# A change to a kernel

A Trainium2 kernel in raw Bass for eight cores. Each change is traced through the code before it is run; then its result is given, and at the end why.

## The inputs

From the reference program:

~~~python
D_MODEL = 1024
BATCH = 32
SEQ = 2048
DEPTH = 2
DEC_BATCH = 16
DEC_SEQ = 32
D_MIX = D_MODEL
W_A = D_MIX // 2
W_B = D_MIX - W_A
H_A = 8
DH_A = W_A // H_A
A_CHUNK = 128
CONV_K = 31
CONV_STATE = CONV_K - 1
D_IN = 3 * W_A + 3 * W_B
ALPHA = (2 * DEPTH) ** 0.25
BETA = (8 * DEPTH) ** -0.25
LN_EPS = 1e-5
def setup_inputs(seed: int = 0) -> dict:
    key = jax.random.key(seed)
    ks = jax.random.split(key, 16)
    f32 = jnp.float32
    nrm = lambda k, s: jax.random.normal(k, s, dtype=f32)
    return {
        "x_prompt": nrm(ks[0], (BATCH, SEQ, D_MODEL)),
        "x_sample": nrm(ks[1], (DEC_BATCH, DEC_SEQ, D_MODEL)),
        "cache_conv": 0.5 * nrm(ks[2], (DEPTH, DEC_BATCH, CONV_STATE, W_B)),
        "w_in": nrm(ks[3], (DEPTH, D_MODEL, D_IN)) * D_MODEL ** -0.5,
        "a_ln_g": 1.0 + 0.02 * nrm(ks[4], (DEPTH, W_A)),
        "a_ln_b": 0.02 * nrm(ks[5], (DEPTH, W_A)),
        "a_ws": nrm(ks[6], (DEPTH, H_A, A_CHUNK, A_CHUNK)) * (0.5 * A_CHUNK ** -0.5),
        "a_bias": 1.0 + 0.02 * nrm(ks[7], (DEPTH, H_A, A_CHUNK)),
        "b_conv_w": nrm(ks[8], (DEPTH, CONV_K, W_B)) * CONV_K ** -0.5,
        "b_conv_b": 0.02 * nrm(ks[9], (DEPTH, W_B)),
        "b_ln_g": 1.0 + 0.02 * nrm(ks[10], (DEPTH, W_B)),
        "b_ln_b": 0.02 * nrm(ks[11], (DEPTH, W_B)),
        "w_out": nrm(ks[12], (DEPTH, D_MIX, D_MODEL)) * (D_MIX ** -0.5 * BETA),
        "post_ln_g": 1.0 + 0.02 * nrm(ks[13], (DEPTH, D_MODEL)),
        "post_ln_b": 0.02 * nrm(ks[14], (DEPTH, D_MODEL)),
    }
~~~

## The kernel

This version passes the check below. Parts that the changes do not touch are left out, as marked.

~~~python
import contextlib
import numpy as np
import concourse.bass as bass
import concourse.mybir as mybir
from concourse.bass_utils import run_bass_kernel_spmd
F32 = mybir.dt.float32
BF16 = mybir.dt.bfloat16
I32 = mybir.dt.int32
AF = mybir.ActivationFunctionType
ALU = mybir.AluOpType
NCORES = 8
D = 1024
DEPTH = 2
SEQ = 2048
DEC_SEQ = 32
WA = 512
CONV_K = 31
HIST = 30
ALPHA = float((2 * DEPTH) ** 0.25)
LN_EPS = 1e-5
TT = 512
NBANK = 8
WBLOCKS = {"bg": 2048, "bv": 1536, "gb": 2560, "v": 512, "u": 0, "ga": 1024, "o0": 0, "o1": 512}
WNAMES = list(WBLOCKS)
class Unit:
    def __init__(self, n, layer, tile, first, last, sample, nj, pt, row0, segs, seqs):
        self.n, self.layer, self.tile = n, layer, tile
        self.first, self.last, self.sample = first, last, sample
        self.nj, self.pt, self.row0, self.segs, self.seqs = nj, pt, row0, segs, seqs
        self.T = sum(k for _, k in segs)
class Ring:
    def __init__(self, size):
        self.size, self.uses, self.at, self.emptied = size, [], {}, {"A": 0, "D": 0}
    def add(self, key, eng):
        self.emptied[eng] += 1
        self.at[key] = len(self.uses)
        self.uses.append((eng, self.emptied[eng]))
    def buf(self, key):
        return self.at[key] % self.size
    def full(self, key):
        return self.at[key] + 1
    def empty(self, key):
        return self.uses[self.at[key]][1]
    def before(self, key):
        i = self.at[key] - self.size
        return self.uses[i] if i >= 0 else None
def build_nc(n_seq=4, seq_len=SEQ, n_samp=2):
    assert seq_len % TT == 0
    nc = bass.Bass("TRN2", target_bir_lowering=False)
    dr = lambda name, shape, dt=F32, kind="ExternalInput": nc.dram_tensor(name, shape, dt, kind=kind).ap()
    tiles_per_seq = seq_len // TT
    n_tiles = n_seq * tiles_per_seq
    NS = n_samp * DEC_SEQ
    NTOK = n_tiles * TT + NS
    xp = dr("xp", [n_tiles * TT, D])
    xs = dr("xs", [NS, D])
    xpT = dr("xpT", [n_tiles, 128, 8, TT])
    xsT = dr("xsT", [128, 8, NS])
    cch = dr("cch", [128, DEPTH, 4, n_samp, HIST])
    wb = dr("wb", [DEPTH, 8, 128, 8, 512])
# ... lines 61 to 77 left out
    units = []
# ... lines 79 to 86 left out
    NU = len(units)
    LU = NU // DEPTH
    J, SB, CV = [0], [0], [0]
    CH = [[0] for _ in range(4)]
    for un in units:
        J.append(J[-1] + un.nj)
        SB.append(SB[-1] + 16 * 16)
        CV.append(CV[-1] + (len(un.segs) if un.last else 0))
        for j in range(4):
            CH[j].append(CH[j][-1] + (1 if j < un.nj else 0))
    LASTS = [0]
    for un in units:
        LASTS.append(LASTS[-1] + int(un.last))
    pb = Ring(NBANK)
    def ring_out(p):
        for i in range(2 * p.nj):
            pb.add((p.n, "out", i), "D")
    def ring_sample(un):
        n = un.n
        for kind, cnt in [("bg", 4), ("bv", 4), ("gb", 4), ("v", un.nj), ("u", 4), ("ga", 4)]:
            for m in range(cnt):
                pb.add((n, kind, m), "D" if kind == "bv" else "A")
        ring_out(units[n - 1])
        for kind, cnt in [("conv", 4), ("sgu", 4)]:
            for m in range(cnt):
                pb.add((n, kind, m), "D" if kind == "sgu" else "A")
        pb.add((n, "mean", 0), "A")
        pb.add((n, "sq", 0), "D")
    for un in units:
# ... lines 116 to 119 left out
        for m in range(4):
            pb.add((n, "bg", m), "A")
        for m in range(4):
            pb.add((n, "bv", m), "D")
        for m in range(4):
            pb.add((n, "gb", m), "A")
        if n:
            ring_out(units[n - 1])
            for m in range(4):
                pb.add((n, "conv", m), "A")
        for j in range(un.nj):
            pb.add((n, "v", j), "A")
        if n:
            pb.add((n, "mean", 0), "A")
            pb.add((n, "sq", 0), "D")
        for m in range(4):
            pb.add((n, "u", m), "A")
        if n == 0:
            for l in range(DEPTH):
                pb.add(("bt", l), "D")
        for m in range(4):
            pb.add((n, "ga", m), "A")
        if n == 0:
            for m in range(4):
                pb.add((n, "conv", m), "A")
            pb.add((n, "mean", 0), "A")
            pb.add((n, "sq", 0), "D")
        for m in range(4):
            pb.add((n, "sgu", m), "D")
    ring_out(units[-1])
    es = contextlib.ExitStack()
    with es:
        sb = lambda name, shape, dt=F32: es.enter_context(nc.sbuf_tensor(name, shape, dt))
        sem = lambda name: es.enter_context(nc.semaphore("s_" + name))
        s_grp = sem("grp")
        s_ev = {"A": sem("ev_act"), "D": sem("ev_dve")}
        s_tril = sem("tril")
        s_cw = sem("cw")
        s_vec = sem("vec")
        s_cch = sem("cch")
        s_bt0 = sem("bt0")
        s_avb = sem("avb")
        s_pg = sem("pg")
        s_wm = sem("wm")
        s_wmts = sem("wmts")
        s_set = sem("set")
        s_mh = sem("mh")
        s_trb = sem("trb")
        s_wst = sem("wst")
        s_wmk = sem("wmk")
        s_vbb = sem("vbb")
        s_w = {b: sem("w_" + b) for b in WNAMES}
        s_xT = [sem(f"xT{i}") for i in range(2)]
        s_xTt = [sem(f"xTt{i}") for i in range(2)]
        s_xload = [sem(f"xload{i}") for i in range(4)]
        s_xst = [sem(f"xst{i}") for i in range(4)]
        s_xbst = [sem(f"xbst{i}") for i in range(4)]
        s_avl = sem("avl")
        s_hist = sem("hist")
        s_sb = sem("sb")
        s_al = sem("al")
        s_ocs = sem("ocs")
        s_ovs = sem("ovs")
        s_bn = sem("bn")
        s_mv = sem("mv")
        s_veps = sem("veps")
        s_vrs = sem("vrs")
        s_vsh = sem("vsh")
# ... lines 188 to 198 left out
        s_ps = sem("ps")
        s_wb = sem("wb")
        s_xo = sem("xo")
        W = {b: sb("w_" + b, [128, 8, 512], BF16) for b in WNAMES}
        xT = [sb(f"xT{i}", [128, 8, TT], BF16) for i in range(2)]
        yT = sb("yT", [128, 8, TT], BF16)
        xres = [sb(f"xres{i}", [128, D]) for i in range(4)]
        tmpa = [sb(f"tmpa{i}", [128, TT]) for i in range(4)]
# ... lines 207 to 210 left out
        sgb = sb("sgb", [128, 4, TT])
        cT = sb("cT", [128, 4, TT])
        cbf = sb("cbf", [128, 4, TT], BF16)
        csq = sb("csq", [128, 4, TT], BF16)
        mean_sb = sb("mean_sb", [128, TT])
        rstd_b = sb("rstd_b", [128, TT])
# ... lines 217 to 227 left out
        sm4 = sb("sm4", [128, 4])
        Wst = sb("Wst", [128, 16, 8, 32], BF16)
        wTt = sb("wTt", [128, DEPTH, 16, 8])
        WmT = [sb(f"WmT{l}", [128, 8, 128], BF16) for l in range(DEPTH)]
        WmTs = [sb(f"WmTs{l}", [64, 2, 8, 32], BF16) for l in range(DEPTH)]
        Bt = [sb(f"Bt{l}", [128, 4, 128]) for l in range(DEPTH)]
        pg = sb("pg", [128, D])
        pbb = sb("pbb", [128, D])
        cvec = sb("cvec", [128, DEPTH, 4, 4])
        trilb = sb("trilb", [128, 128], BF16)
        i32m = sb("i32m", [128, 32])
        onesb = sb("onesb", [128, 128], BF16)
        agc, cbc, bgc, bbc = (lambda l, m: cvec[:, l, 0, m:m + 1]), (lambda l, m: cvec[:, l, 1, m:m + 1]), \
            (lambda l, m: cvec[:, l, 2, m:m + 1]), (lambda l, m: cvec[:, l, 3, m:m + 1])
        tril_f = mean_sb[:, 0:128]
        avb_f = [cT[:, l, :] for l in range(DEPTH)]
        vbb = [csq[:, l, :] for l in range(DEPTH)]
        junk = nt_a[:].bitcast(BF16).rearrange("p (b t) -> p b t", t=TT)
        half = lambda t, h: t[:, 2 * h:2 * h + 2, :].rearrange("p m t -> p (m t)").bitcast(F32)
        tmpd = [half(cbf, 0), half(cbf, 1), half(csq, 0), half(csq, 1)]
        ostage, avg_s, avb_s = tTt[0:NS, 0, :], tTt[0:NS, 1, :], tTt[0:NS, 2, :]
        vnx = vn[:, 1:3, :].rearrange("p b t -> p (b t)").bitcast(F32)
        def b_tanh(un, m):
            return rstd_b[:, 64 * m:64 * m + un.T] if un.sample else tmpa[m][:, 0:un.T]
        def b_gb(un, m):
            return rstd_b[:, 256 + 64 * m:256 + 64 * m + un.T] if un.sample else sgb[:, m, 0:un.T]
        def b_v(un, j):
            return mean_sb[:un.pt, :] if un.sample else tmpa[j][:un.pt, :]
        def b_u(un, m):
            return vnx[:, 64 * m:64 * m + un.T] if un.sample else tTt[:, m, 0:un.T]
        def b_ga(un, m):
            return vnx[:, 256 + 64 * m:256 + 64 * m + un.T] if un.sample else tmpa[m][:, 0:un.T]
        def b_sgu(un, m):
            return tmpd[m][:, 64:64 + un.T] if un.sample else tmpd[m][:, 0:un.T]
        banks = [es.enter_context(nc.psum_tensor(f"pb{i}", [128, 512], F32)) for i in range(NBANK)]
        bank = lambda key: banks[pb.buf(key)]
        def views(un):
            if un.sample:
                return a2T[:, :, 0:128].rearrange("p m (s c) -> p m s c", c=64), Sb
            return a2T[:, :, :].unsqueeze(2), Sb
        def xT_ready(n):
            if n < LU:
                return s_xT[n % 2], 16 * (n // 2 + 1)
            return s_xTt[n % 2], 16 * len([i for i in range(LU, n + 1) if i % 2 == n % 2])
        def pe_free(e, key):
            if pb.before(key):
                eng, c = pb.before(key)
                e.wait_ge(s_ev[eng], c)
        def pe_in_block(e, un, kind):
            x = xT[un.n % 2]
            if un.n % LU == 0:
                e.wait_ge(s_w[kind], 16 * (un.layer + 1))
            for m in range(4):
                key = (un.n, kind, m)
                pe_free(e, key)
                for k in range(8):
                    ins = e.matmul(bank(key)[:, 0:un.T], lhsT=W[kind][:, k, 128 * m:128 * m + 128], rhs=x[:, k, 0:un.T],
                                   start=(k == 0), stop=(k == 7))
                ins.then_inc(s_grp, 1)
        def pe_v(e, un):
            x = xT[un.n % 2]
            if un.n % LU == 0:
                e.wait_ge(s_w["v"], 16 * (un.layer + 1))
            for j in range(un.nj):
                key = (un.n, "v", j)
                pe_free(e, key)
                for k in range(8):
                    ins = e.matmul(bank(key)[:un.pt, :], lhsT=x[:, k, 128 * j:128 * j + un.pt], rhs=W["v"][:, k, :],
                                   start=(k == 0), stop=(k == 7))
                ins.then_inc(s_grp, 1)
        def pe_conv(e, un):
            a2v, Sv = views(un)
            if un.n % LU == 0:
                e.wait_ge(s_wst, un.layer + 1)
            e.wait_ge(s_sb, SB[un.n + 1])
            for m in range(4):
                key = (un.n, "conv", m)
                pe_free(e, key)
                for mm in range(8):
                    for g in range(4):
                        out = bank(key)[32 * g:32 * g + 32, 0:un.T]
                        if un.sample:
                            out = out.rearrange("p (s c) -> p s c", c=DEC_SEQ)
                            rhs = Sv[:, 4 * m + g, 4 * mm:4 * mm + 64 * len(un.segs)].rearrange(
                                "p (s c) -> p s c", c=64)[:, :, 0:DEC_SEQ]
                        else:
                            rhs = Sv[:, 4 * m + g, 4 * mm:4 * mm + un.T]
                        ins = e.matmul(out, lhsT=Wst[:, 4 * m + g, mm, :], rhs=rhs, start=(mm == 0), stop=(mm == 7),
                                       tile_position=(0, 32 * g))
                ins.then_inc(s_grp, 1)
        def pe_stats(e, un):
            for kind, src in [("mean", cbf), ("sq", csq)]:
                key = (un.n, kind, 0)
                pe_free(e, key)
                e.wait_ge(s_ev["A"], pb.empty((un.n, "conv", 3)))
                for m in range(4):
                    ins = e.matmul(bank(key)[:, 0:un.T], lhsT=onesb[:], rhs=src[:, m, 0:un.T], start=(m == 0), stop=(m == 3))
                ins.then_inc(s_grp, 1)
        def pe_bias(e):
            for l in range(DEPTH):
                key = ("bt", l)
                pe_free(e, key)
                e.wait_ge(s_wmk, l + 1)
                e.wait_ge(s_vbb, l + 1)
                for m in range(4):
                    for hh in range(2):
                        h = 2 * m + hh
                        ins = e.matmul(bank(key)[64 * hh:64 * hh + 64, 128 * m:128 * m + 128], lhsT=vbb[l][:, 64 * h:64 * h + 64],
                                       rhs=WmT[l][:, h, :], start=True, stop=True, tile_position=(0, 64 * hh))
                ins.then_inc(s_grp, 1)
        def pe_sgu(e, un):
            l = un.layer
            if un.sample and l == 0:
                e.wait_ge(s_wmts, 16 * 2 * DEPTH)
            e.wait_ge(s_vn, J[un.n + 1])
            for m in range(4):
                key = (un.n, "sgu", m)
                pe_free(e, key)
                if un.sample:
                    for s, (c0, w) in enumerate(un.segs):
                        for hh in range(2):
                            h = 2 * m + hh
                            ins = e.matmul(bank(key)[64 * hh:64 * hh + 64, c0:c0 + w], lhsT=vn[0:64, 0, 64 * h:64 * h + 64],
                                           rhs=WmTs[l][0:64, s, h, 0:w], start=True, stop=True, tile_position=(0, 64 * hh))
                else:
                    for j in range(un.nj):
                        for hh in range(2):
                            h = 2 * m + hh
                            ins = e.matmul(bank(key)[64 * hh:64 * hh + 64, 128 * j:128 * j + 128],
                                           lhsT=vn[:, j, 64 * h:64 * h + 64], rhs=WmT[l][:, h, :], start=True, stop=True,
                                           tile_position=(0, 64 * hh))
                ins.then_inc(s_grp, 1)
        def pe_out(e, un):
            if un.n % LU == 0:
                e.wait_ge(s_w["o0"], 16 * (un.layer + 1))
                e.wait_ge(s_w["o1"], 16 * (un.layer + 1))
            e.wait_ge(s_ya, 4 * un.n + 4)
            e.wait_ge(s_yb, 4 * un.n + 4)
            for j in range(un.nj):
                for n2 in range(2):
                    key = (un.n, "out", 2 * j + n2)
                    pe_free(e, key)
                    for k in range(8):
                        ins = e.matmul(bank(key)[:un.pt, :], lhsT=yT[:, k, 128 * j:128 * j + un.pt],
                                       rhs=W["o0" if n2 == 0 else "o1"][:, k, :], start=(k == 0), stop=(k == 7))
                    ins.then_inc(s_grp, 1)
        def pe_program(e):
            e.wait_ge(s_set, 4)
            for un in units:
                n = un.n
                e.wait_ge(*xT_ready(n))
                pe_in_block(e, un, "bg")
                pe_in_block(e, un, "bv")
                pe_in_block(e, un, "gb")
                if un.sample:
                    pe_v(e, un)
                    pe_in_block(e, un, "u")
                    pe_in_block(e, un, "ga")
                    pe_out(e, units[n - 1])
                    pe_conv(e, un)
                    pe_sgu(e, un)
                    pe_stats(e, un)
                    continue
                if n:
                    pe_out(e, units[n - 1])
                    pe_conv(e, un)
                    pe_v(e, un)
                    pe_stats(e, un)
                    pe_in_block(e, un, "u")
                    pe_in_block(e, un, "ga")
                else:
                    pe_v(e, un)
                    pe_in_block(e, un, "u")
                    pe_bias(e)
                    pe_in_block(e, un, "ga")
                    pe_conv(e, un)
                    pe_stats(e, un)
                pe_sgu(e, un)
            pe_out(e, units[-1])
        def act_cs(e, un):
            n, l, T = un.n, un.layer, un.T
            for m in range(4):
                e.wait_ge(s_cn, 8 * n + 2 * m + 2)
                e.activation(out=cT[:, m, 0:T], in_=cT[:, m, 0:T], func=AF.Silu, scale=bgc(l, m),
                             bias=bbc(l, m)).then_inc(s_cs, 1)
        def act_out(e, un):
            n, PT = un.n, un.pt
            for j in range(un.nj):
                for n2 in range(2):
                    key = (n, "out", 2 * j + n2)
                    e.wait_ge(s_ev["D"], pb.empty(key))
                    if J[n] + j:
                        e.wait_ge(s_sq, 2 * (J[n] + j) + n2 - 1)
                    e.activation(out=junk[:PT, n2, :], in_=xres[j][:PT, 512 * n2:512 * n2 + 512], func=AF.Square,
                                 accum_out=pst[:PT, j, 1, n2:n2 + 1]).then_inc(s_sq, 1)
        def act_bg(e, un):
            n, T = un.n, un.T
            for m in range(4):
                key = (n, "bg", m)
                e.wait_ge(s_grp, pb.full(key))
                if un.sample:
                    e.wait_ge(s_cn, 8 * n)
                elif n:
                    e.wait_ge(s_um, 4 * (n - 1) + m + 1)
                e.activation(out=b_tanh(un, m), in_=bank(key)[:, 0:T], func=AF.Tanh, scale=0.5).then_inc(s_ev["A"], 1)
        def act_gb(e, un):
            n, T = un.n, un.T
            if n and not un.sample:
                e.wait_ge(s_yb, 4 * n)
            for m in range(4):
                key = (n, "gb", m)
                e.wait_ge(s_grp, pb.full(key))
                e.activation(out=b_gb(un, m), in_=bank(key)[:, 0:T], func=AF.Silu).then_inc(s_ev["A"], 1)
        def act_conv(e, un):
            n, l, T = un.n, un.layer, un.T
            if n:
                e.wait_ge(s_ya, 4 * n)
                e.wait_ge(s_yb, 4 * n)
            else:
                e.wait_ge(s_vec, 16)
                e.wait_ge(s_grp, pb.full(("bt", DEPTH - 1)))
            for m in range(4):
                key = (n, "conv", m)
                e.wait_ge(s_grp, pb.full(key))
                e.activation(out=cT[:, m, 0:T], in_=bank(key)[:, 0:T], func=AF.Identity, bias=cbc(l, m), scale=1.0)
                e.activation(out=csq[:, m, 0:T], in_=bank(key)[:, 0:T], func=AF.Square, bias=cbc(l, m), scale=1.0)
                e.activation(out=cbf[:, m, 0:T], in_=bank(key)[:, 0:T], func=AF.Identity, bias=cbc(l, m),
                             scale=1.0).then_inc(s_ev["A"], 1)
        def act_mean(e, un):
            n, T = un.n, un.T
            key = (n, "mean", 0)
            e.wait_ge(s_grp, pb.full(key))
            if n:
                e.wait_ge(s_sq, 2 * J[n])
            e.copy(out=mean_sb[:, 0:T], in_=bank(key)[:, 0:T])
            e.activation(out=nt_a[:, 0:T], in_=bank(key)[:, 0:T], func=AF.Square).then_inc(s_ev["A"], 1)
        def act_v(e, un):
            n, PT = un.n, un.pt
            e.wait_ge(s_ev["D"], pb.empty((n, "bv", 3)))
            for j in range(un.nj):
                key = (n, "v", j)
                e.wait_ge(s_grp, pb.full(key))
                e.activation(out=b_v(un, j), in_=bank(key)[:PT, :], func=AF.Gelu).then_inc(s_ev["A"], 1)
        def act_u(e, un):
            n, T = un.n, un.T
            if n and units[n - 1].sample:
                e.wait_ge(s_ovs, 16 * (un.layer + 1))
            for m in range(4):
                key = (n, "u", m)
                e.wait_ge(s_grp, pb.full(key))
                e.activation(out=b_u(un, m), in_=bank(key)[:, 0:T], func=AF.Gelu).then_inc(s_ev["A"], 1)
        def act_vn(e, un):
            n, l, PT = un.n, un.layer, un.pt
            e.wait_ge(s_vsh, n + 1)
            for j in range(un.nj):
                e.activation(out=vn[:PT, j, :], in_=b_v(un, j), func=AF.Identity, scale=sm1[:PT, j:j + 1],
                             bias=sm4[:PT, j:j + 1]).then_inc(s_vn, 1)
        def act_nav(e, un):
            PT = un.pt
            e.wait_ge(s_ya, 4 * un.n)
            e.activation(out=ostage, in_=b_v(un, 0), func=AF.Identity, scale=sm1[:PT, 0:1],
                         bias=sm4[:PT, 0:1]).then_inc(s_vf, 1)
            e.wait_ge(s_vf, un.layer + 1)
        def act_ga(e, un):
            n, T = un.n, un.T
            e.wait_ge(s_vn, J[n + 1])
            for m in range(4):
                key = (n, "ga", m)
                e.wait_ge(s_grp, pb.full(key))
                e.activation(out=b_ga(un, m), in_=bank(key)[:, 0:T], func=AF.Silu).then_inc(s_ev["A"], 1)
        def act_unit(e, un):
# ... lines 499 to 501 left out
            if un.sample:
# ... lines 503 to 507 left out
                act_out(e, units[n - 1])
                act_conv(e, un)
                act_nav(e, un)
                act_mean(e, un)
                act_cs(e, un)
                return
            if n:
                act_out(e, units[n - 1])
                act_conv(e, un)
                act_v(e, un)
                act_mean(e, un)
                act_u(e, un)
                act_vn(e, un)
                act_ga(e, un)
            else:
                act_v(e, un)
                act_u(e, un)
                act_vn(e, un)
                act_ga(e, un)
                act_conv(e, un)
                act_mean(e, un)
            if n + 1 == NU or not units[n + 1].sample:
                act_cs(e, un)
        def act_program(e):
            for un in units:
                act_unit(e, un)
            act_out(e, units[-1])
        def dve_wst(e, l):
            e.scalar_tensor_tensor(
                out=Wst[:].rearrange("p g m c -> p (g m) c"),
                in0=wTt[:, l].rearrange("p g m -> p (g m)").unsqueeze(2).broadcast_to([128, 128, 32]), scalar=0.5,
                in1=i32m[:].unsqueeze(1).broadcast_to([128, 128, 32]), op0=ALU.mult, op1=ALU.mult).then_inc(s_wst, 1)
        def dve_prologue(e):
            e.memset(onesb[:], 1.0 / 512.0).then_inc(s_set, 1)
            e.memset(a2T[:], 0.0).then_inc(s_set, 1)
            e.memset(WmTs[0][:], 0.0).then_inc(s_set, 1)
            e.memset(WmTs[1][:], 0.0).then_inc(s_set, 1)
            e.wait_ge(s_cw, 16 * 2)
            dve_wst(e, 0)
            e.wait_ge(s_tril, 16)
            e.tensor_copy(out=trilb[:], in_=tril_f).then_inc(s_trb, 1)
        def dve_bias_operands(e):
            e.wait_ge(s_trb, 1)
            e.wait_ge(s_avb, 16 * DEPTH)
            for l in range(DEPTH):
                e.tensor_copy(out=vbb[l], in_=avb_f[l]).then_inc(s_vbb, 1)
            e.wait_ge(s_wm, 16 * DEPTH)
            for l in range(DEPTH):
                e.tensor_tensor(out=WmT[l][:], in0=WmT[l][:], in1=trilb[:].unsqueeze(1).broadcast_to([128, 8, 128]),
                                op=ALU.mult).then_inc(s_wmk, 1)
        def dve_bias(e):
            for l in range(DEPTH):
                key = ("bt", l)
                e.wait_ge(s_bt0, 16 * 2 * DEPTH)
                e.wait_ge(s_grp, pb.full(key))
                e.tensor_tensor(out=Bt[l][:], in0=bank(key)[:, :].rearrange("p (m q) -> p m q", q=128), in1=Bt[l][:],
                                op=ALU.add).then_inc(s_ev["D"], 1)
            e.wait_ge(s_ev["D"], pb.empty(("bt", DEPTH - 1)))
        def dve_yb(e, un):
            n, T = un.n, un.T
            for m in range(4):
                e.wait_ge(s_cs, 4 * n + m + 1)
                e.tensor_tensor(out=yT[:, 4 + m, 0:T], in0=cT[:, m, 0:T], in1=b_gb(un, m), op=ALU.mult).then_inc(s_yb, 1)
        def dve_norm(e, un, j):
            n, PT = un.n, un.pt
            xr = xres[j]
            e.wait_ge(s_ps, J[n] + j + 1)
            e.scalar_tensor_tensor(out=xr[:PT, :], in0=xr[:PT, :], scalar=psc[:PT, j, 0:1], in1=pg[:PT, :],
                                   op0=ALU.subtract, op1=ALU.mult).then_inc(s_wb, 1)
            e.wait_ge(s_wb, J[n] + j + 1)
            e.scalar_tensor_tensor(out=xr[:PT, :], in0=xr[:PT, :], scalar=prs[:PT, j:j + 1], in1=pbb[:PT, :],
                                   op0=ALU.mult, op1=ALU.add).then_inc(s_xo, 1)
        def dve_out(e, un):
            n, PT = un.n, un.pt
            for j in range(un.nj):
                for n2 in range(2):
                    key = (n, "out", 2 * j + n2)
                    e.wait_ge(s_grp, pb.full(key))
                    if n2 == 0:
                        e.wait_ge(s_xload[j], 16 * CH[j][n + 1])
# ... lines 588 to 590 left out
                if j == 0 and n % LU == 0:
                    e.wait_ge(s_pg, 16 * 2 * (un.layer + 1))
                if j:
                    dve_norm(e, un, j - 1)
            dve_norm(e, un, un.nj - 1)
        def dve_nav(e, un):
            l = un.layer
            e.wait_ge(s_avl, 16 * 2 * (l + 1))
            e.wait_ge(s_vf, l + 1)
            e.tensor_tensor(out=ostage, in0=ostage, in1=avg_s, op=ALU.mult).then_inc(s_vfd, 1)
            e.wait_ge(s_vfd, 2 * l + 1)
            e.tensor_tensor(out=ostage, in0=ostage, in1=avb_s, op=ALU.add).then_inc(s_vfd, 1)
        def dve_bv(e, un):
# ... lines 604 to 608 left out
            for m in range(4):
                key = (n, "bv", m)
                e.wait_ge(s_ev["A"], pb.empty((n, "bg", m)))
                e.wait_ge(s_grp, pb.full(key))
                for s, (c0, w) in enumerate(segs):
                    ins = e.scalar_tensor_tensor(out=a2v[:, m, s, HIST:HIST + w], in0=b_tanh(un, m)[:, c0:c0 + w], scalar=1.0,
# ... lines 615 to 620 left out
        def dve_rstd(e, un):
            n, T = un.n, un.T
            key = (n, "sq", 0)
            e.wait_ge(s_ev["A"], pb.empty((n, "mean", 0)))
            e.wait_ge(s_grp, pb.full(key))
            e.scalar_tensor_tensor(out=nt_a[:, 0:T], in0=bank(key)[:, 0:T], scalar=LN_EPS, in1=nt_a[:, 0:T],
                                   op0=ALU.add, op1=ALU.subtract).then_inc(s_ev["D"], 1)
            x, y = nt_a[:, 0:T], rstd_b[:, 0:T]
            ta, xh = tmpd[0][:, 0:T], tmpd[2][:, 0:T]
            r0 = 9 * n
            e.wait_ge(s_ev["D"], pb.empty(key))
            e.tensor_scalar(out=y.bitcast(I32), in0=x.bitcast(I32), scalar1=1, scalar2=None,
                            op0=ALU.arith_shift_right).then_inc(s_rs, 1)
            e.wait_ge(s_rs, r0 + 1)
            e.tensor_scalar(out=y.bitcast(I32), in0=y.bitcast(I32), scalar1=-1, scalar2=0x5f3759df, op0=ALU.mult,
                            op1=ALU.add).then_inc(s_rs, 1)
            e.tensor_scalar(out=xh, in0=x, scalar1=-0.5, scalar2=None, op0=ALU.mult).then_inc(s_rs, 1)
            for it in range(2):
                e.wait_ge(s_rs, r0 + 3 * it + 3)
                e.tensor_tensor(out=ta, in0=y, in1=y, op=ALU.mult).then_inc(s_rs, 1)
                e.wait_ge(s_rs, r0 + 3 * it + 4)
                e.tensor_tensor(out=ta, in0=ta, in1=xh, op=ALU.mult).then_inc(s_rs, 1)
                e.wait_ge(s_rs, r0 + 3 * it + 5)
                e.scalar_tensor_tensor(out=y, in0=ta, scalar=1.5, in1=y, op0=ALU.add, op1=ALU.mult).then_inc(s_rs, 1)
        def dve_vbn(e, un):
            n, nj, PT = un.n, un.nj, un.pt
            for j in range(nj):
                e.wait_ge(s_ev["A"], pb.empty((n, "v", j)))
                e.bn_stats(out=st6v[:PT, j, :], in_=b_v(un, j)).then_inc(s_bn, 1)
                e.wait_ge(s_bn, J[n] + j + 1)
                e.bn_aggr(out=mv[:PT, j, :], in_=st6v[:PT, j, :]).then_inc(s_mv, 1)
        def dve_vshift(e, un):
            n, nj, PT = un.n, un.nj, un.pt
            e.wait_ge(s_vrs, n + 1)
            e.wait_ge(s_mv, J[n + 1])
            e.scalar_tensor_tensor(out=sm4[:PT, 0:nj], in0=mv[:PT, 0:nj, 0], scalar=-1.0, in1=sm1[:PT, 0:nj],
                                   op0=ALU.mult, op1=ALU.mult).then_inc(s_vsh, 1)
        def dve_cnorm(e, un):
            n, T = un.n, un.T
            e.wait_ge(s_rs, 9 * n + 9)
            for m in range(4):
                e.tensor_tensor(out=cT[:, m, 0:T], in0=cT[:, m, 0:T], in1=mean_sb[:, 0:T], op=ALU.subtract).then_inc(s_cn, 1)
                e.wait_ge(s_cn, 8 * n + 2 * m + 1)
                e.tensor_tensor(out=cT[:, m, 0:T], in0=cT[:, m, 0:T], in1=rstd_b[:, 0:T], op=ALU.mult).then_inc(s_cn, 1)
        def dve_sgu(e, un):
            n, l, T = un.n, un.layer, un.T
            lc = un.segs[0][1] if un.sample else 128
            for m in range(4):
                key = (n, "sgu", m)
                e.wait_ge(s_grp, pb.full(key))
                e.scalar_tensor_tensor(
                    out=b_sgu(un, m).rearrange("p (c q) -> p c q", q=lc),
                    in0=bank(key)[:, 0:T].rearrange("p (c q) -> p c q", q=lc), scalar=agc(l, m),
                    in1=Bt[l][:, m, 0:lc].unsqueeze(1).broadcast_to([128, T // lc, lc]), op0=ALU.mult,
                    op1=ALU.add).then_inc(s_ev["D"], 1)
        def dve_program(e):
            dve_prologue(e)
            for un in units:
                n = un.n
                if n == LU:
                    e.wait_ge(s_grp, pb.full((n - 1, "conv", 3)))
                    dve_wst(e, 1)
                dve_bv(e, un)
                if un.sample:
                    dve_yb(e, units[n - 1])
                    dve_vbn(e, un)
                    dve_vshift(e, un)
                    dve_out(e, units[n - 1])
                    dve_sgu(e, un)
                    dve_rstd(e, un)
                    dve_cnorm(e, un)
                    dve_yb(e, un)
                    dve_nav(e, un)
                    continue
                if n:
                    dve_out(e, units[n - 1])
                    dve_vbn(e, un)
                    dve_rstd(e, un)
                    dve_vshift(e, un)
                else:
                    dve_bias_operands(e)
                    dve_vbn(e, un)
                    dve_vshift(e, un)
                    dve_bias(e)
                    dve_rstd(e, un)
                dve_cnorm(e, un)
                dve_sgu(e, un)
                if n + 1 == NU or not units[n + 1].sample:
                    dve_yb(e, un)
            dve_out(e, units[-1])
        def pool_weight(e, l, b):
            if l:
                last = {"o0": ("out", 2 * units[LU - 1].nj - 2), "o1": ("out", 2 * units[LU - 1].nj - 1),
                        "v": ("v", units[LU - 1].nj - 1)}.get(b, (b, 3))
                e.wait_ge(s_grp, pb.full((LU - 1,) + last))
            e.dma_start(out=W[b][:], in_=wb[l, WNAMES.index(b)]).then_inc(s_w[b], 16)
        def pool_xT(e, n):
            un = units[n]
            if n >= 2:
                e.wait_ge(s_grp, pb.full((n - 2, "ga", 3)))
            src = xsT if un.sample else xpT[un.tile]
            e.dma_start(out=xT[n % 2][:, :, 0:un.T], in_=src).then_inc(s_xT[n % 2], 16)
        def pool_hist(e, un):
            n = un.n
            a2v, Sv = views(un)
            if n:
                e.wait_ge(s_sb, SB[n])
            else:
                e.wait_ge(s_set, 4)
            if un.sample:
                e.wait_ge(s_cch, 16)
                e.tensor_scalar(out=a2v[:, :, :, 0:HIST], in0=chs[:, un.layer], scalar1=2.0, scalar2=None,
                                op0=ALU.mult).then_inc(s_hist, 1)
            elif un.first:
                e.memset(a2T[:, :, 0:HIST], 0.0).then_inc(s_hist, 1)
            else:
                e.tensor_copy(out=a2T[:, :, 0:HIST], in_=a2T[:, :, TT:TT + HIST]).then_inc(s_hist, 1)
        def pool_out(e, un):
            n, PT = un.n, un.pt
            for j in range(un.nj):
# ... lines 741 to 756 left out
                e.tensor_tensor(out=prs[:PT, j:j + 1], in0=psc[:PT, j, 3:4], in1=mhalf[:PT, 0:1], op=ALU.pow).then_inc(s_ps, 1)
            if un.layer == 0:
                for j in range(un.nj):
                    e.wait_ge(s_xo, J[n] + j + 1)
                    r = un.row0 + 128 * j
                    e.dma_start(out=x1b[r:r + PT, :], in_=xres[j][:PT, :]).then_inc(s_xbst[j], 16)
        def pool_vrstd(e, un):
            n, nj, PT = un.n, un.nj, un.pt
            e.wait_ge(s_mv, J[n + 1])
            if n:
                e.wait_ge(s_vn, J[n])
                if units[n - 1].sample:
                    e.wait_ge(s_vf, un.layer + 1)
            e.tensor_scalar(out=sm0[:PT, 0:nj], in0=mv[:PT, 0:nj, 1], scalar1=LN_EPS, scalar2=None,
                            op0=ALU.add).then_inc(s_veps, 1)
            e.wait_ge(s_veps, n + 1)
            e.tensor_tensor(out=sm1[:PT, 0:nj], in0=sm0[:PT, 0:nj], in1=mhalf[:PT, 0:nj], op=ALU.pow).then_inc(s_vrs, 1)
        def pool_um(e, un):
            for m in range(4):
                e.wait_ge(s_ev["A"], pb.empty((un.n, "ga", m)))
                e.tensor_tensor(out=b_u(un, m), in0=b_u(un, m), in1=b_ga(un, m), op=ALU.mult).then_inc(s_um, 1)
        def pool_ya(e, un):
            n, T = un.n, un.T
            for m in range(4):
                e.wait_ge(s_ev["D"], pb.empty((n, "sgu", m)))
                e.wait_ge(s_um, 4 * n + m + 1)
                e.tensor_tensor(out=yT[:, m, 0:T], in0=b_sgu(un, m), in1=b_u(un, m), op=ALU.mult).then_inc(s_ya, 1)
        def pool_program(e):
            pool_xT(e, 0)
            pool_weight(e, 0, "bg")
            pool_weight(e, 0, "bv")
            e.memset(mhalf[:], -0.5).then_inc(s_mh, 1)
            pool_hist(e, units[0])
            pool_weight(e, 0, "gb")
            for l in range(DEPTH):
                e.dma_start(out=WmT[l][:], in_=a_wsT[l]).then_inc(s_wm, 16)
            for b in ["v", "u", "ga"]:
                pool_weight(e, 0, b)
            e.wait_ge(s_mh, 1)
            for un in units:
                n = un.n
                if n == 0:
                    e.wait_ge(s_sb, SB[1])
                if n + 1 < LU:
                    pool_xT(e, n + 1)
                if n == 0:
                    pool_weight(e, 0, "o0")
                    pool_weight(e, 0, "o1")
                if n == LU - 1:
                    pool_weight(e, 1, "bg")
                    pool_weight(e, 1, "bv")
                if un.sample:
                    pool_vrstd(e, un)
                    pool_um(e, un)
                if n:
                    pool_out(e, units[n - 1])
                if n + 1 < NU:
                    if un.last:
                        e.wait_ge(s_ev["D"], pb.empty((n, "bv", 3)))
                        ns = len(un.segs)
                        e.tensor_scalar(out=alast[:, :, 0:ns, :], in0=alast[:, :, 0:ns, :], scalar1=0.5, scalar2=None,
                                        op0=ALU.mult).then_inc(s_al, 1)
                    pool_hist(e, units[n + 1])
                elif un.last:
                    e.wait_ge(s_ev["D"], pb.empty((n, "bv", 3)))
                    e.tensor_scalar(out=alast[:, :, 0:1, :], in0=alast[:, :, 0:1, :], scalar1=0.5, scalar2=None,
                                    op0=ALU.mult).then_inc(s_al, 1)
                if n == LU - 1:
                    pool_weight(e, 1, "gb")
                if n == LU:
                    pool_weight(e, 1, "o0")
                    pool_weight(e, 1, "o1")
                if not un.sample:
                    pool_vrstd(e, un)
                    if n == LU - 1:
                        pool_weight(e, 1, "v")
                        pool_weight(e, 1, "u")
                        pool_weight(e, 1, "ga")
                    pool_um(e, un)
                pool_ya(e, un)
            pool_out(e, units[-1])
        def sp_prologue(e):
            e.dma_start(out=wTt[:], in_=convw).then_inc(s_cw, 16)
            e.dma_start(out=i32m[:], in_=c_i32).then_inc(s_cw, 16)
            e.dma_start(out=tril_f, in_=c_tril).then_inc(s_tril, 16)
            e.dma_start(out=cvec[:], in_=chvec).then_inc(s_vec, 16)
            for l in range(DEPTH):
                e.dma_start(out=avb_f[l], in_=a_ln_b[l].partition_broadcast(128)).then_inc(s_avb, 16)
            for l in range(DEPTH):
                for hh in range(2):
                    e.dma_start(out=Bt[l][64 * hh:64 * hh + 64, :, :],
                                in_=a_bias[l, hh].rearrange("m q -> (m q)").partition_broadcast(64)
                                .rearrange("p (m q) -> p m q", q=128)).then_inc(s_bt0, 16)
            e.dma_start(out=chs[:], in_=cch).then_inc(s_cch, 16)
        def sp_params(e, l):
            e.dma_start(out=pg[:], in_=post_ln_g[l].partition_broadcast(128)).then_inc(s_pg, 16)
            e.dma_start(out=pbb[:], in_=post_ln_b[l].partition_broadcast(128)).then_inc(s_pg, 16)
        def sp_xT(e, n):
            un, src = units[n], units[n - LU]
            e.wait_ge(s_grp, pb.full((n - 2, "ga", 3)))
            for j in range(src.nj):
                e.wait_ge(s_xbst[j], 16 * CH[j][src.n + 1])
            e.dma_start_transpose(out=xT[n % 2][:, :, 0:un.T], in_=x1b[un.row0:un.row0 + un.T, :]).then_inc(s_xTt[n % 2], 16)
        def sp_shuffle(e, un):
            n, segs = un.n, un.segs
            ncol = 124 if un.sample else TT + 28
            e.wait_ge(s_ev["D"], pb.empty((n, "bv", 3)))
            if n:
                e.wait_ge(s_grp, pb.full((n - 1, "conv", 3)))
            for s in range(4):
                for q in range(4):
                    e.dma_start(out=Sb[32 * s:32 * s + 32, :, 0:ncol].rearrange("p (m f) c -> p m f c", f=4)[:, :, q, :],
                                in_=a2T[32 * q:32 * q + 32, :, s:s + ncol]).then_inc(s_sb, 16)
            if un.sample:
                e.wait_ge(s_ya, 4 * n)
                e.dma_start(out=avg_s, in_=a_ln_g[un.layer].partition_broadcast(NS)).then_inc(s_avl, 16)
                e.dma_start(out=avb_s, in_=a_ln_b[un.layer].partition_broadcast(NS)).then_inc(s_avl, 16)
        def sp_store(e, un):
            n, PT = un.n, un.pt
            for j in range(un.nj):
                r = un.row0 + 128 * j
                e.wait_ge(s_xo, J[n] + j + 1)
                if un.layer == 0:
                    dst = x1f[r:r + PT, :]
                elif un.sample:
                    dst = ys
                else:
                    dst = yp[r:r + PT, :]
                e.dma_start(out=dst, in_=xres[j][:PT, :]).then_inc(s_xst[j], 16)
            if un.sample:
                e.wait_ge(s_vfd, 2 * un.layer + 2)
                e.dma_start(out=nav[un.layer], in_=ostage).then_inc(s_ovs, 16)
        def sp_xload(e, un):
            n, PT = un.n, un.pt
            for j in range(un.nj):
                r = un.row0 + 128 * j
                if CH[j][n]:
                    e.wait_ge(s_xst[j], 16 * CH[j][n])
                    e.wait_ge(s_xbst[j], 16 * CH[j][min(n, LU)])
                if un.layer == 0:
                    src = xs if un.sample else xp[r:r + PT, :]
                else:
                    e.wait_ge(s_xst[j], 16 * CH[j][n - LU + 1])
                    src = x1f[r:r + PT, :]
                e.dma_start(out=xres[j][:PT, :], in_=src).then_inc(s_xload[j], 16)
        def sp_program(e):
            sp_prologue(e)
            for un in units:
                n = un.n
                if LU <= n + 1 < NU:
                    sp_xT(e, n + 1)
                sp_shuffle(e, un)
                if n:
                    sp_store(e, units[n - 1])
                if n == 0:
                    sp_params(e, 0)
                    for l in range(DEPTH):
                        e.wait_ge(s_wmk, l + 1)
                        for s2 in range(2):
                            e.dma_start(out=WmTs[l][32 * s2:32 * s2 + 32, s2, :, :],
                                        in_=WmT[l][0:32, :, 0:32]).then_inc(s_wmts, 16)
                if n == LU:
                    sp_params(e, 1)
                sp_xload(e, un)
                if un.last:
                    e.wait_ge(s_al, LASTS[n + 1])
                    for s in range(len(un.segs)):
                        e.dma_start(out=(ncs if un.sample else ncp)[un.layer, un.seqs[s]],
                                    in_=alast[:, :, s, 2:32]).then_inc(s_ocs, 16)
            sp_store(e, units[-1])
# ... lines 927 to 929 left out
            e.wait_ge(s_ovs, 16 * DEPTH)
        with nc.allow_non_contiguous_dma(reason="small parameter gathers and conv rows"):
            with nc.Block() as block:
                @block.tensor
                def _(e):
                    pe_program(e)
                @block.scalar
                def _(e):
                    act_program(e)
                @block.vector
                def _(e):
                    dve_program(e)
                @block.gpsimd
                def _(e):
                    pool_program(e)
                @block.sync
                def _(e):
                    sp_program(e)
    return nc
_CONSTS = None
def _consts():
    global _CONSTS
    if _CONSTS is None:
        k = np.arange(128)
        _CONSTS = {
            "c_tril": (k[:, None] <= k[None, :]).astype(np.float32),
            "c_i32": (k[:, None] % 32 == np.arange(32)[None, :]).astype(np.float32),
        }
    return _CONSTS
_NC_CACHE = {}
def kernel(x_prompt, x_sample, cache_conv, w_in, a_ln_g, a_ln_b, a_ws, a_bias, b_conv_w, b_conv_b,
# ... lines 961 to 964 left out
    wb = [[(w_out if b in ("o0", "o1") else w_in)[l][:, c0:c0 + 512].reshape(8, 128, 512).transpose(1, 0, 2)
           for b, c0 in WBLOCKS.items()] for l in range(DEPTH)]
# ... lines 967 to 996 left out
    R = res.results
# ... lines 998 to 1006 left out
~~~

## The check

Each version is built for the chip and then run in the instruction-level simulator with its race detector on. The run must end, and the outputs must be finite and agree with the reference within bounds. A version can fail by a data race, a semaphore race, a deadlock, NaN or inf, wrong values, a read of memory that it has not written, or a refusal by the build. The simulator fills memory that was never written with NaN and refuses most reads of bytes that still belong to an earlier tile. The race detector takes semaphore waits and drains, with what follows from them, as order. Queue order serves between TensorE's matmuls and transposes, except in the row-tile case below; on another engine it does not order a compute instruction's write after an earlier compute instruction's read, whatever the distance. It also counts as data races, when nothing orders them, two engines on one PSUM bank and 32-partition quadrant, reads included; two matmuls from different row tiles of one tiling mode into one bank and quadrant; and two Pool instructions in which different Q7 cores both read or both write the same 16 partitions, the cores being counted from each operand's start partition. A wait on an engine's compute instruction covers its earlier compute instructions. Most reads of SBUF or PSUM bytes last written under another tensor's name are refused, padding included.

## Change 1, to the kernel above

~~~diff
--- before.py
+++ after.py
@@ -135,13 +135,13 @@
         for m in range(4):
             pb.add((n, "u", m), "A")
         if n == 0:
-            for l in range(DEPTH):
-                pb.add(("bt", l), "D")
+            for m in range(4):
+                pb.add((n, "conv", m), "A")
         for m in range(4):
             pb.add((n, "ga", m), "A")
         if n == 0:
-            for m in range(4):
-                pb.add((n, "conv", m), "A")
+            for l in range(DEPTH):
+                pb.add(("bt", l), "D")
             pb.add((n, "mean", 0), "A")
             pb.add((n, "sq", 0), "D")
         for m in range(4):
@@ -169,6 +169,8 @@
         s_wmk = sem("wmk")
         s_vbb = sem("vbb")
         s_w = {b: sem("w_" + b) for b in WNAMES}
+        s_w0 = [sem(f"w0_{i}") for i in range(2)]
+        s_xTh = sem("xTh")
         s_xT = [sem(f"xT{i}") for i in range(2)]
         s_xTt = [sem(f"xTt{i}") for i in range(2)]
         s_xload = [sem(f"xload{i}") for i in range(4)]
@@ -240,8 +242,8 @@
         agc, cbc, bgc, bbc = (lambda l, m: cvec[:, l, 0, m:m + 1]), (lambda l, m: cvec[:, l, 1, m:m + 1]), \
             (lambda l, m: cvec[:, l, 2, m:m + 1]), (lambda l, m: cvec[:, l, 3, m:m + 1])
         tril_f = mean_sb[:, 0:128]
-        avb_f = [cT[:, l, :] for l in range(DEPTH)]
-        vbb = [csq[:, l, :] for l in range(DEPTH)]
+        avb_f = [yT[:, 2 * l:2 * l + 2, :].rearrange("p k t -> p (k t)").bitcast(F32) for l in range(DEPTH)]
+        vbb = [xT[1][:, l, :] for l in range(DEPTH)]
         junk = nt_a[:].bitcast(BF16).rearrange("p (b t) -> p b t", t=TT)
         half = lambda t, h: t[:, 2 * h:2 * h + 2, :].rearrange("p m t -> p (m t)").bitcast(F32)
         tmpd = [half(cbf, 0), half(cbf, 1), half(csq, 0), half(csq, 1)]
@@ -275,9 +277,13 @@
                 e.wait_ge(s_ev[eng], c)
         def pe_in_block(e, un, kind):
             x = xT[un.n % 2]
-            if un.n % LU == 0:
-                e.wait_ge(s_w[kind], 16 * (un.layer + 1))
-            for m in range(4):
+            if un.n == LU:
+                e.wait_ge(s_w[kind], 16 if kind == "bg" else 32)
+            elif un.n == 0 and kind != "bg":
+                e.wait_ge(s_w[kind], 16)
+            for m in range(4):
+                if un.n == 0 and kind == "bg" and m % 2 == 0:
+                    e.wait_ge(s_w0[m // 2], 16)
                 key = (un.n, kind, m)
                 pe_free(e, key)
                 for k in range(8):
@@ -376,6 +382,8 @@
             for un in units:
                 n = un.n
                 e.wait_ge(*xT_ready(n))
+                if n == 0:
+                    e.wait_ge(s_xTh, 16)
                 pe_in_block(e, un, "bg")
                 pe_in_block(e, un, "bv")
                 pe_in_block(e, un, "gb")
@@ -398,9 +406,9 @@
                 else:
                     pe_v(e, un)
                     pe_in_block(e, un, "u")
+                    pe_conv(e, un)
+                    pe_in_block(e, un, "ga")
                     pe_bias(e)
-                    pe_in_block(e, un, "ga")
-                    pe_conv(e, un)
                     pe_stats(e, un)
                 pe_sgu(e, un)
             pe_out(e, units[-1])
@@ -445,7 +453,6 @@
                 e.wait_ge(s_yb, 4 * n)
             else:
                 e.wait_ge(s_vec, 16)
-                e.wait_ge(s_grp, pb.full(("bt", DEPTH - 1)))
             for m in range(4):
                 key = (n, "conv", m)
                 e.wait_ge(s_grp, pb.full(key))
@@ -523,8 +530,8 @@
                 act_v(e, un)
                 act_u(e, un)
                 act_vn(e, un)
+                act_conv(e, un)
                 act_ga(e, un)
-                act_conv(e, un)
                 act_mean(e, un)
             if n + 1 == NU or not units[n + 1].sample:
                 act_cs(e, un)
@@ -698,9 +705,9 @@
                     dve_rstd(e, un)
                     dve_vshift(e, un)
                 else:
-                    dve_bias_operands(e)
                     dve_vbn(e, un)
                     dve_vshift(e, un)
+                    dve_bias_operands(e)
                     dve_bias(e)
                     dve_rstd(e, un)
                 dve_cnorm(e, un)
@@ -782,16 +789,21 @@
                 e.wait_ge(s_um, 4 * n + m + 1)
                 e.tensor_tensor(out=yT[:, m, 0:T], in0=b_sgu(un, m), in1=b_u(un, m), op=ALU.mult).then_inc(s_ya, 1)
         def pool_program(e):
-            pool_xT(e, 0)
-            pool_weight(e, 0, "bg")
+            src = xsT if units[0].sample else xpT[units[0].tile]
+            e.dma_start(out=xT[0][:, 0:4, 0:units[0].T], in_=src[:, 0:4, :]).then_inc(s_xTh, 16)
+            e.dma_start(out=xT[0][:, 4:8, 0:units[0].T], in_=src[:, 4:8, :]).then_inc(s_xT[0], 16)
+            for h in range(2):
+                e.dma_start(out=W["bg"][:, :, 256 * h:256 * h + 256],
+                            in_=wb[0, 0][:, :, 256 * h:256 * h + 256]).then_inc(s_w0[h], 16)
             pool_weight(e, 0, "bv")
             e.memset(mhalf[:], -0.5).then_inc(s_mh, 1)
             pool_hist(e, units[0])
             pool_weight(e, 0, "gb")
+            pool_weight(e, 0, "v")
+            pool_weight(e, 0, "u")
             for l in range(DEPTH):
                 e.dma_start(out=WmT[l][:], in_=a_wsT[l]).then_inc(s_wm, 16)
-            for b in ["v", "u", "ga"]:
-                pool_weight(e, 0, b)
+            pool_weight(e, 0, "ga")
             e.wait_ge(s_mh, 1)
             for un in units:
                 n = un.n
@@ -840,6 +852,8 @@
             e.dma_start(out=i32m[:], in_=c_i32).then_inc(s_cw, 16)
             e.dma_start(out=tril_f, in_=c_tril).then_inc(s_tril, 16)
             e.dma_start(out=cvec[:], in_=chvec).then_inc(s_vec, 16)
+        def sp_params0(e):
+            e.wait_ge(s_w["gb"], 16)
             for l in range(DEPTH):
                 e.dma_start(out=avb_f[l], in_=a_ln_b[l].partition_broadcast(128)).then_inc(s_avb, 16)
             for l in range(DEPTH):
@@ -905,6 +919,8 @@
                 n = un.n
                 if LU <= n + 1 < NU:
                     sp_xT(e, n + 1)
+                if n == 0:
+                    sp_params0(e)
                 sp_shuffle(e, un)
                 if n:
                     sp_store(e, units[n - 1])
~~~

### Trace

1. The diff, hunk by hunk.
 - Ring: in unit 0 the four conv keys move before ga, and the two bt keys move after ga.
 - New semaphores `s_w0[0..1]` and `s_xTh`.
 - `avb_f` moves from `cT` to `yT` bytes; `vbb` moves from `csq[:, l, :]` to `xT[1][:, l, :]`.
 - `pe_in_block`: new weight waits for unit 0 and for unit LU.
 - `pe_program`: a wait on `s_xTh`, and for unit 0 the order u, conv, ga, bias, stats.
 - `act_conv`: the unit 0 wait on the bt group is removed. `act_unit`: conv comes before ga.
 - `dve_program`: `dve_bias_operands` moves after `dve_vshift`.
 - `pool_program`: xT[0] and W["bg"] are loaded in halves; the WmT loads move after v and u.
 - SP: the tail of `sp_prologue` becomes `sp_params0`, behind a wait on `s_w["gb"]`, called before the first shuffle.

2. Ring order against engine order for unit 0. Uses by index: bg 0-3, bv 4-7, gb 8-11, v 12-15, u 16-19, conv 20-23, ga 24-27, bt 28-29, mean 30, sq 31, sgu 32-35 (nj taken as 4, since TT is 512). PE issues v, u, conv, ga, bias, mean, sq, sgu after the three blocks, so the `s_grp` counts match. ACT's evacuations among the printed lines run v, u, conv, ga, mean, which is its ring order; the start of `act_unit` is left out. DVE empties bt, then sq, then sgu, with bv before them. The counts agree.

3. Can the new order deadlock? bt 28 takes bank 4 after conv 0 (use 20, ACT); mean 30 waits for conv 2, sq 31 for conv 3, ga 24 for u 0 and conv 20 for v 0. Each of these is released by ACT earlier in its own order. `act_vn` waits `s_vsh` 1, from `dve_vshift`, which waits `s_vrs` 1 from `pool_vrstd`. Pool reaches that after `e.wait_ge(s_sb, SB[1])`, 256, which comes from the SP shuffle after bv. DVE no longer stands on `s_wm` and `s_avb` before that chain, so the chain got shorter. No cycle shows.

4. SP's new wait. `sp_params0` waits `s_w["gb"]` for 16. Pool issues that load after `pool_hist`, which for n = 0 waits `s_set` 4, incremented by the first four DVE memsets. DVE then waits `s_cw` and `s_tril`, whose DMAs remain in `sp_prologue` ahead of the new wait. The avb, Bt and cch loads all follow and are still issued. SP's later wait on `s_wmk` now needs DVE to have finished `dve_vshift`; nothing upstream of that needs SP's xload of unit 0. No hang.

5. Weight counts. W["bg"] in layer 0 increments only `s_w0`, so `s_w["bg"]` reaches 16 with layer 1; the LU wait of 16 is right for bg, and 32 is right for the others. Column blocks m = 0, 1 lie in columns 0-255, covered by `s_w0[0]`, and m = 2, 3 in 256-511, covered by `s_w0[1]`. For xT[0], the first half raises `s_xTh` and the second raises `s_xT[0]` to 16, which is `xT_ready(0)`; PE waits for both. Each of these loads has a semaphore of its own, as the Trainium skill's DMA page advises. This closes.

6. `avb_f` in `yT`. Slices 2l and 2l+1 give 1024 bf16, bitcast to 512 fp32, the width of `a_ln_b[l]`. The SP DMAs write them, and DVE reads after `s_avb` 32. The first `yT` overwrite is by `pool_ya` (slices 0-3), which waits for an sgu evacuation by DVE. That evacuation follows the vbb copies through `s_vbb`, `pe_bias`, and the later PE groups. `dve_yb` writes only slices 4-7. So `yT` is safe.

7. The removed wait in `act_conv`. It protected `cT` (avb_f) and `csq` (vbb) from ACT's conv writes. Neither now holds bias operands, so the wait has no remaining job there. `mean_sb` holds `tril_f`; `act_mean` waits for the mean group, which PE issues after `pe_bias`, itself behind `s_wmk`, which follows the trilb copy. That closes too.

8. `vbb` in `xT[1]`. Question: who else writes `xT[1]` while unit 0 runs? In `pool_program`, for n = 0:
 `e.wait_ge(s_sb, SB[1])`, then `if n + 1 < LU: pool_xT(e, n + 1)`.
 `pool_xT(e, 1)` has its wait only under `if n >= 2`, so no wait applies. It issues
 `e.dma_start(out=xT[n % 2][:, :, 0:un.T], in_=src).then_inc(s_xT[n % 2], 16)`
 into all eight slices of `xT[1]`, the first T columns. With 16 prompt tiles per layer, LU exceeds 1. Whatever unit 1's T is, 512 or 64, columns from 0 up of slices 0 and 1 are inside that write.

9. The other side: `e.tensor_copy(out=vbb[l], in_=avb_f[l]).then_inc(s_vbb, 1)` writes `xT[1][:, 0, :]` and `xT[1][:, 1, :]`. Then `pe_bias` reads `vbb[l][:, 64 * h:64 * h + 64]` as lhsT.

10. Is the DMA ordered before the copies? The direct way would be for DVE to wait on `s_xT[1]`, or on something after such a wait. DVE's waits up to the copies are on bv evacuation, `s_ev["A"]` for v, `s_bn`, `s_vrs`, `s_mv`, `s_trb` and `s_avb`. `s_vrs` comes from Pool after it *issued* the DMA, and the Trainium skill's DMA page says only the full completion count shows that the data landed; issue shows nothing. The only waiter on `s_xT[1]` among the printed lines is PE's `e.wait_ge(*xT_ready(n))` at n = 1, after all of unit 0's groups, `pe_bias` included. So DMA before copy is not ordered.

11. Is the DMA ordered after the copies and the bias read? Pool issues it after `s_sb` 256 alone. That follows bv of unit 0 and not `s_vbb` or the bt group. In fact `dve_vshift` needs `pool_vrstd`, which Pool runs after `pool_xT(e, 1)`, so the copies are always issued after the DMA was issued. Neither direction is ordered by completion: DMA write against DVE write, and DMA write against PE read of slices 0 and 1. `pool_program` is printed whole, so no hidden wait sits between.

12. What would the data be? If the copies land last, unit 1 multiplies a_ln_b values in slices 0 and 1 in place of x. If the DMA lands last, the bias matmuls may read x. Wrong values follow in either order, but the unordered access pair is what the detector meets first.

13. Remaining places. The old home `csq` is now written only by `act_conv` before use, and `tmpd` aliases in `dve_rstd` are used after the sq group. `WmT` loads moved later on Pool, still counted by `s_wm` 32. The bg halves are legal strided loads with 256 contiguous columns. No other fault shows.

14. Weighing: the certain fault is the `xT[1]` collision between the unit 1 load, with no wait but `s_sb`, and the `vbb` copies. It exists on every schedule, and it occurs in unit 0, before any output. Wrong values would be its consequence. The forecast is a data race.

Verdict before the run: it fails with a data race (chance of passing: 3 in 100).

### Result

The version failed with a data race.

~~~text
RaceCondition: Single-core race (core 0)
WRITE(xT1) without proper synchronization with prior op WRITE(xT1) that updates s_xT1 to 16, but this WRITE only waited on s_xT1 >= 0. The prior op is SDMA packets on SWDGE queue 0 (qPoolDynamic) engines 0,1,2,3,4,5,6,7,8,9,10,11,12,13,14,15 (#11 on engine 0).
Prior Instruction I-23540 :  PL DMACopy out=[dt.bfloat16@xT1_set:[[4096, 128], [1, 4096]]] in=[dt.float32@xpT_set+524288:[[4096, 128], [1, 4096]]] queue=qPoolDynamic mode=Copy oob_is_err=True cce_op=AluOpType.bypass single_packet=False ant_dge_precooked=False  update:S[s_xT1]+=16
Current Instruction I-19563 : DVE TensorCopy out=[dt.bfloat16@xT1_set:[[4096, 128], [1, 512]]] in=[dt.float32@yT_set:[[2048, 128], [1, 512]]]  update:S[s_vbb]++1
~~~

## Trying a fix

Steps 8 to 11 of the trace found this fault. The prior I-23540 is Pool's unit 1 load, which takes `s_xT1` to 16; the current I-19563 is DVE's `vbb` copy, waiting for 0. `vbb` needs bytes idle until the bias matmuls finish: `yT` slices 4 and 5.

~~~diff
--- before.py
+++ after.py
@@ -244,5 +244,5 @@
         tril_f = mean_sb[:, 0:128]
         avb_f = [yT[:, 2 * l:2 * l + 2, :].rearrange("p k t -> p (k t)").bitcast(F32) for l in range(DEPTH)]
-        vbb = [xT[1][:, l, :] for l in range(DEPTH)]
+        vbb = [yT[:, 4 + l, :] for l in range(DEPTH)]
         junk = nt_a[:].bitcast(BF16).rearrange("p (b t) -> p b t", t=TT)
         half = lambda t, h: t[:, 2 * h:2 * h + 2, :].rearrange("p m t -> p (m t)").bitcast(F32)
~~~

The copies leave `xT[1]`. `avb_f` holds slices 0 to 3 of `yT`, so 4 and 5 are free and equally wide. Their next writer is `dve_yb` on DVE, after `dve_bias` has waited for both bt groups, which orders it behind the PE reads and the copies. `pool_ya` touches only slices 0 to 3. No count or space changes. The remaining risk is a second fault from the reordered conv group or a left-out line, and looks small. Chance of passing: 90 in 100.

The patched version passed the check.

The run confirms that the fault is gone and that the check finds no other; the patched version was not run on a chip. The patch cures the fault: the copies and the unit 1 load no longer share bytes. It adds no wait and gives up no part of the change or overlap. The moved waits, halved loads and reordered groups passed together, so none is proven alone. No further place needs mending.

## Why change 1 failed

The rule that decides the case is the one step 10 takes from the Trainium skill's DMA page: only the full semaphore increment shows that data has landed, so the chain through `s_vrs` proves only that Pool issued the load. Before the change the same `pool_xT` was harmless, because `vbb` lay in `csq`, guarded by the bt wait in `act_conv`.

A chip could be harmed: a copy landing after the load leaves `a_ln_b` in unit 1's input (not run).

The trace in hindsight. The forecast was right, by the reported cause. Steps 8 to 11 decided it, and step 10's reading of issue against completion agrees with the message.

False statements:
- Step 3: "so the chain got shorter" is one-sided. DVE's waits on `s_wm` and `s_avb` left the chain, but SP's shuffle, which is on it, now stands behind `e.wait_ge(s_w["gb"], 16)` in `sp_params0`.
- Step 10: "after all of unit 0's groups". The eight `(0, "out", i)` groups come after the n = 1 wait, since `pe_out(e, units[n - 1])` follows it; `pe_bias` does precede it. The step's list of DVE's waits is also incomplete: it leaves out `s_cw`, `s_tril`, `s_hist`, the bg evacuations on `s_ev["A"]` and the bv groups on `s_grp`, none of which follows the landing of the `xT[1]` load. Nor is n = 1 the only wait on `s_xT[1]`: the same PE line waits on it again, for higher counts, at each later odd n below `LU`; those waits come later still and order nothing here.
- Step 11: "after `s_sb` 256 alone". Pool has also waited on `s_set` 4 and `s_mh` 1; neither orders the copies. Step 14 repeats this with "no wait but `s_sb`".
- Step 12: "Wrong values follow in either order". A load landing after the bias matmuls have read `vbb` leaves both right.

The pass of the patched version supports closing steps 2 to 7 under the check. No second fault showed.

To carry over. When a temporary is moved into another buffer, list every writer and reader of that buffer, prefetch DMAs for the next unit included, and see that each is ordered before the temporary's first write or after its last use. For a DMA against compute instructions, the first takes the DMA's completion, as its full completion count shows, and the second takes an order before its issue, each by waits or drains and what follows from them.
